# A change to a kernel

A Trainium2 kernel in raw Bass. Each change is traced through the code before it is run; then its result is given, and at the end why.

## The inputs

From the reference program:

~~~python
D_MODEL = 1024
BATCH = 1
SEQ = 1024
DEPTH = 1
D_MIX = 2 * D_MODEL
D_POOL = D_MIX // 2
D_MLSTM = D_MIX - D_POOL
POOL_WINDOWS = (2, 4, 8, 16)
N_POOL_GROUPS = len(POOL_WINDOWS)
POOL_GROUP_DIM = D_POOL // N_POOL_GROUPS
N_HEADS = 4
HEAD_DIM = D_MLSTM // N_HEADS
QKV_BLOCK = 4
N_QKV_BLOCKS = D_MLSTM // QKV_BLOCK
CONV_WIDTH = 5
CHUNK = 128
N_DIRS = 2
EPS = 1e-6
NEG_INF = -1e30
D_MIX_2 = D_MODEL
HEAD_DIM_2 = 64
W_A = D_MIX_2 // 4
W_B = D_MIX_2 // 4
W_C = D_MIX_2 - W_A - W_B
N_HEADS_A = W_A // HEAD_DIM_2
N_Q_HEADS = W_C // HEAD_DIM_2
GQA_GROUP = 4
N_KV_HEADS = N_Q_HEADS // GQA_GROUP
KV_W = N_KV_HEADS * HEAD_DIM_2
CONV_WIDTH_2 = 31
CONV_PAD = CONV_WIDTH_2 // 2
WINDOW = 128
BLOCK = 128
N_BUCKETS = 32
MAX_DISTANCE = 128
LN_EPS = 1e-5
NEG_INF_2 = -1e30
DEEPNORM_ALPHA = (2 * DEPTH) ** 0.25
DEEPNORM_BETA = (8 * DEPTH) ** -0.25
SPLITS = (W_A, W_A, W_A,
          W_B, W_B, W_B,
          W_C, KV_W, KV_W, W_C)
_drawn_inputs = setup_inputs
def setup_inputs(seed=0):
    out = dict(first_inputs(seed))
    for name, value in second_inputs(seed + 1).items():
        if name != "x":
            out[name + "_2"] = value
    return out
def setup_inputs(seed=0):
    import zlib
    import numpy as np
    out = dict(_drawn_inputs(seed))
    spreads = {}
    factors = {'conv_b': 3.953,
     'ln_in_b_2': 2.77,
     'gmlp_ln_g_2': 8.0,
     'gmlp_ln_b_2': 53.043,
     'b_spatial_2': 6.273,
     'conv_b_2': 8.0,
     'conv_ln_g_2': 8.0,
     'conv_ln_b_2': 39.963,
     'attn_sink_2': 64.0,
     'rel_bias_2': 5.475,
     'post_ln_b_2': 2.737}
    for name, (base, spread) in spreads.items():
        noise = np.random.default_rng([zlib.crc32(name.encode()), seed]).standard_normal(out[name].shape)
        drawn = base * np.exp(spread * noise) if base else spread * noise
        out[name] = __import__('jax').numpy.asarray(drawn.astype(out[name].dtype))
    for name, factor in factors.items():
        out[name] = (out[name] * factor).astype(out[name].dtype)
    return out
~~~

## The kernel

This version passes the check below. Parts that the changes do not touch are left out, as marked.

~~~python
from contextlib import ExitStack
import numpy as np
import concourse.bass as bass
from concourse import mybir
F32 = mybir.dt.float32
F32R = mybir.dt.float32r
ALU = mybir.AluOpType
ACT = mybir.ActivationFunctionType
AX_X = mybir.AxisListType.X
P = 128
S = 1024
D = 1024
NT = S // P
KT = D // P
HALF = 512
CW = 256
# ... lines 17 to 22 left out
NH = 4
HD = 256
TAPS = 5
NU = NH * NT * 2
ROWS = 2 * NH * NT
AUG = HD + 1
# ... lines 29 to 33 left out
RELS = 512
BAND = 3 * P
V_G, V_PS, V_CB, V_MH, V_SK, V_CW = 0, 8, 16, 24, 32, 40
# ... lines 37 to 40 left out
V_LG = V_GB + 2
V_LB = V_LG + 2
V_N = V_LB + 2
# ... lines 44 to 47 left out
def shape_constants():
# ... lines 49 to 61 left out
    hot = np.zeros((33, RELS), np.float32)
# ... lines 63 to 82 left out
def build(nc, I, out):
# ... lines 84 to 86 left out
    for _, _, layout in plan:
        first.append(first[-1] + size[layout])
    NCH = len(plan)
    W_POOL, W_OP, W_MX, W_MZ, W_OM, W_2 = 0, 8, 12, 16, 20, 24
# ... lines 91 to 113 left out
    nm_t = nc.dram_tensor("nmax", [ROWS, P], F32)
# ... lines 115 to 117 left out
    with ctx:
        def sb(name, shape, dt=F32):
            return ctx.enter_context(nc.sbuf_tensor(name, shape, dt))
        def region(kb4, *groups):
            found = []
            for group in groups:
                with ExitStack() as tmp:
                    found += [tmp.enter_context(nc.sbuf_tensor(n, s, t)) for n, s, t in group]
            sb(f"pad_{groups[0][0][0]}", [P, kb4])
            return found
        def sem(name):
            return ctx.enter_context(nc.semaphore(name))
        wraw = sb("wraw", [P, KT, CW])
# ... lines 131 to 144 stand in the diff
            [("glu", [P, 2, GPAD], F32), ("_h", [P, 6 * S - 2 * GPAD - 4], F32), ("agb", [P, 2, S], F32)],
        )
        xr, yp_hi, um, ym_hi, x2_hi, res = region(
# ... lines 148 to 157 left out
        def y2(j, part):
            if j < 4:
                return y2a[:, (j + 2) % 4, part, :]
            return (y2b, y2c)[j // 2 - 2][:, j % 2, part, :]
        (_k, vrow, vrow2, junk, relst, hot,
# ... lines 163 to 169 stand in the diff
         _a, wsr, wsT, sg, bb, bsb,
         pog, pob) = region(
            8976,
            [("_k", [P, 4 * XPAD], F32), ("vrow", [V_CW2, P], F32), ("vrow2", [V_N - V_CW2, P], F32), ("junk", [P, D], F32),
             ("relst", [8, RELS], F32), ("hot", [33, RELS], F32)],
            [("px", [P, 2, XPAD], F32), ("pta", [P, XPAD], F32), ("ptb", [P, XPAD], F32),
             ("sz", [P, 2, S], F32), ("yr", [P, 2, HALF], F32), ("pw", [P, 2, 2, CW], F32)],
            [("hst", [P, 2, NT, CW], F32)],
            [("cva", [P, 2, S], F32), ("mzs", [P, 2, HALF], F32), ("bd", [P, KT, P], F32),
# ... lines 179 to 185 stand in the diff
             ("rpc", [ROWS, 4], F32), ("rms8", [36, 4, NT], F32), ("rn", [ROWS, ROWS], F32)],
            [("hm", [P, 2, NT, CW], F32), ("gob", [P, D], F32), ("lgb", [P, D], F32), ("lbb", [P, D], F32),
             ("sqj", [P, HALF], F32)],
            [("kA", [P, S], F32), ("kB", [P, S], F32), ("vt", [P, NT, P], F32), ("qT2", [P, 2, S], F32),
             ("rbias", [P, 4, BAND], F32), ("sp", [P, 2, 2, SPW], F32), ("pT", [P, 2, BAND], F32)],
            [("_a", [P, 5 * S], F32), ("wsr", [P, 4, P], F32), ("wsT", [P, 4, P], F32), ("sg", [P, 2, HALF], F32),
             ("bb", [P, 2, P], F32), ("bsb", [P, 2, P], F32)],
            [("pog", [P, D], F32), ("pob", [P, D], F32)],
# ... lines 194 to 199 stand in the diff
        relw = sb("relw", [33, 8])
        VT = sb("VT", [P, V_N])
        wn = sb("wn", [P, 3, KT, 4])
        gbias = sb("gbias", [P, 2, 8])
        ones = sb("ones", [P, P])
# ... lines 205 to 207 left out
        rs = sb("rs", [P, NT])
        bn = sb("bn", [P, NT, 2, 6])
        mv = sb("mv", [P, NT, 2])
        den = sb("den", [P, 2, 2])
        sink = sb("sink", [P, 8])
        nsink = sb("nsink", [P, 8])
# ... lines 214 to 219 stand in the diff
        wide = [ctx.enter_context(nc.psum_tensor(f"wide{m}", [P, S], F32)) for m in range(2)]
# ... lines 221 to 233 stand in the diff
            "a_p a_pT a_cg a_y2hi a_vt a_out "
            "g_init g_bd g_bdh g_br g_P g_kw g_ymul g_ymlo g_gob g_xh g_out g_part g_nm g_sk"
        ).split()
# ... lines 237 to 239 left out
        def unit(n):
            h, p, d = n // 16, n % 16 // 2, n % 2
            ck = p if d == 0 else NT - 1 - p
            return h, p, d, ck, d * 32 + h * 8 + ck
# ... lines 244 to 250 stand in the diff
            return (2 * (n // 4) + n % 2, n % 4 // 2) if n >= 12 else (n // 2, n % 2)
        def yt_last(i):
            return hc0[:, 2 * i:2 * i + 2, :].rearrange("p a b -> p (a b)")
        def smz_last(i):
            return qT0[:, i // 2, (i % 2) * HALF:(i % 2 + 1) * HALF]
# ... lines 256 to 265 left out
        def y_tile(n):
# ... lines 267 to 269 left out
            g, hf, p, _ = piece(n - 8)
            return gated[g][:, p, hf * HALF:(hf + 1) * HALF], 4 + 2 * g + p, hf
        @block.sync
        def _(sp_):
# ... lines 274 to 289 left out
            rows = [("norm_in_g", 0), ("pool_scale", 0), ("conv_b", 0), ("mh_norm_w", 0), ("skip_w", 0)]
# ... lines 291 to 347 left out
            for n in range(16):
# ... lines 349 to 354 left out
                if n == 9:
                    sp_.wait_ge(s["v_r"], 1)
                    for d in range(2):
                        for a in range(2):
                            sp_.dma_start(rms8[32 * d:32 * d + 4, a, :],
                                          rp[32 * d:32 * d + 32, a:a + 1]
                                          ).then_inc(s["l_am"], 16)
                if n == 11:
# ... lines 363 to 372 stand in the diff
                if n == 0:
                    sp_.wait_ge(s["t_gate"], 1)
                    sp_.wait_ge(s["a_c"], KT)
                elif n <= 12:
                    sp_.wait_ge(s["g_ymul"], n)
                if n == 12:
                    sp_.wait_ge(s["t_inter"], 3 * 14)
                dst = smzb[:, :] if n < 12 else smz_last(n - 12)
                j, nh = head_quarter(n)
# ... lines 382 to 387 stand in the diff
            sp_.wait_ge(s["g_ymlo"], 16)
            sp_.dma_start(hm[:, 0, :, :], hpool_d[:, :, 2 * CW:3 * CW]).then_inc(s["l_h2"], 16)
            sp_.dma_start(gob[:, :], I["norm_out_g"].partition_broadcast(P)).then_inc(s["l_ln"], 16)
            sp_.dma_start(lgb[:, :], I["ln_in_g_2"].partition_broadcast(P)).then_inc(s["l_ln"], 16)
            sp_.dma_start(lbb[:, :], I["ln_in_b_2"].partition_broadcast(P)).then_inc(s["l_ln"], 16)
            wt(W_OM + 3)
            sp_.wait_ge(s["v_h2"], 2 * NT)
# ... lines 395 to 397 left out
            for t in range(NT):
                sp_.wait_ge(s["v_xh"], t + 1)
                if t < LATE:
                    sp_.wait_ge(s["g_xh"], t + 1)
                sp_.dma_start(res_d[:, t, :], h2[:, t, :]).then_inc(s["o_sp0" if t < 3 else "o_sp1"], 16)
            wt(W_AV)
            sp_.wait_ge(s["a_ss2"], 2 * NT)
            sp_.dma_start(wsr[:, :, :], I["w_spatial_2"][0].rearrange("h i j -> i h j")).then_inc(s["l_rows2"], 16)
            for h in range(4):
                sp_.dma_start(bsb[64 * (h % 2):64 * (h % 2) + 64, h // 2, :],
                              I["b_spatial_2"][0, h].partition_broadcast(64)).then_inc(s["l_rows2"], 16)
# ... lines 409 to 452 left out
        def _(g_):
            def split(w):
                g_.wait_ge(s["l_wraw"], 16 * (w + 1))
                if w != W_2:
                    if w >= 2:
                        g_.wait_ge(s["t_gemm"], done(w - 2))
                    g_.tensor_copy(whi[w % 2][:, :, :], wraw[:, :, :]).then_inc(s["w_hi"], 1)
                g_.wait_ge(s["w_hi"], w + 1)
                g_.tensor_tensor(wlo[w % 2][:, :, :], wraw[:, :, :], whi[w % 2][:, :, :].bitcast(F32),
                                 ALU.subtract).then_inc(s["w_lo"], 1)
# ... lines 463 to 477 left out
            for n in range(3):
                if n:
                    g_.wait_ge(s["t_bt"], 2 * n)
# ... lines 481 to 483 left out
            def heads_blocks(h):
                if h:
                    g_.wait_ge(s["t_hw"], 12 * h)
                else:
                    g_.wait_ge(s["o_mz0"], 128)
                    g_.wait_ge(s["o_mz1"], 128)
                for m in range(2):
                    expand(bdh[:, m, :], 2, 2 * h + m).then_inc(s["g_bdh"], 1)
            def weighted_keys(n):
                _, p, d, ck, r = unit(n)
                h = n // 16
                if p < NT - 1:
                    m = upd_of(h, p, d)
                    if m >= 2:
                        g_.wait_ge(s["t_upd"], m - 1)
# ... lines 499 to 540 stand in the diff
            split(W_OM)
            heads_blocks(0)
            g_.wait_ge(s["l_mask"], 16)
            masked(0)
            split(W_OM + 1)
            for h in range(NH):
# ... lines 547 to 553 stand in the diff
                g_.wait_ge(s["l_ln"], 48)
                g_.wait_ge(s["a_ss2"], NT * half + t + 1)
                sl = slice(half * HALF, (half + 1) * HALF)
                g_.tensor_tensor(h2[:, t, sl], h2[:, t, sl], gob[:, sl], ALU.mult).then_inc(s["g_gob"], 1)
            def offset(t, scaled, row, name):
                g_.wait_ge(s[scaled], t + 1)
                g_.tensor_tensor(h2[:, t, :], h2[:, t, :], row[:, :], ALU.add).then_inc(s[name], 1)
# ... lines 561 to 572 left out
            g_.wait_ge(s["o_sp0"], 48)
            g_.memset(glu[:, :, 0:PAD2], 0.0).then_inc(s["g_init"], 1)
            g_.memset(glu[:, :, PAD2 + S:GPAD], 0.0).then_inc(s["g_init"], 1)
# ... lines 576 to 580 left out
            def split_part(w, part):
# ... lines 582 to 588 left out
                ins = g_.tensor_tensor(wlo[w % 2][:, ks, :], wraw[:, ks, :], whi[w % 2][:, ks, :].bitcast(F32),
# ... lines 590 to 592 left out
            def sinks(x):
                g, _, p, _, _ = pair(x)
                g_.tensor_copy(sp[:, x % 2, :, BAND], nsink[:, 4 * g + 2 * p:4 * g + 2 * p + 2]
                               ).then_inc(s["g_sk"], 1)
            def scale_p(x):
                g, _, _, _, nb = pair(x)
# ... lines 599 to 625 left out
        def _(pe):
            last = {}
            def take(b, name, value):
                if b in last:
                    pe.wait_ge(s[last[b][0]], last[b][1])
                last[b] = (name, value)
                bank_of[name, value] = b
                return bank[b]
# ... lines 634 to 647 left out
            def group(w, i, hi, lo, name, value, between=None, ks=range(KT), ps=None):
                _, _, layout = plan[w]
# ... lines 650 to 681 left out
            pe.transpose(ps[:, V_CW2:V_N], vrow2[:, :], cst[0:V_N - V_CW2, C_ID:C_ID + V_N - V_CW2]
                         ).then_inc(s["t_vec"], 1)
            ring[1] = 1
            def turn_x(hf):
                for j in range(KT):
# ... lines 687 to 691 left out
                    mm.then_inc(s["t_x"], 1)
# ... lines 693 to 698 left out
            for g in range(4):
                for i in range(0 if g else 2, 4):
                    group(2 * g, i, u_hi, u_lo, "a_px", 4 * g + i + 1)
# ... lines 702 to 708 stand in the diff
                pe.wait_ge(s[f"l_pw{g % 2}"], 16 * (g // 2 + 1))
                for i in range(4):
# ... lines 711 to 716 left out
                    mm.then_inc(s["t_mix"], 1)
# ... lines 718 to 791 left out
            def headwise(h, i):
# ... lines 793 to 810 left out
                mm.then_inc(s["t_hw"], 1)
            def scores(h, b):
# ... lines 813 to 819 left out
                mm.then_inc(s["t_st"], 1)
            def turn_h(h, i):
                n = 4 * h + i
                mt, nh = head_quarter(n)[0] % 2, head_quarter(n)[1]
                pe.wait_ge(s["v_hn"], NT * (h + 1) if h < NH - 1 else NT * h + 4 * nh + 4)
# ... lines 825 to 832 left out
            def units(h):
                q, v = qTs[h % 2], vs[h % 2]
# ... lines 835 to 848 stand in the diff
                        ps = take((0, 4)[n % 2], "a_tmp", i + 1)
                        for k in range(2):
                            mm = pe.matmul(ps[:, 0:AUG], q[:, k, ck * P:(ck + 1) * P], Cst[:, d, k, :],
                                           start=(k == 0), stop=(k == 1))
                        mm.then_inc(s["t_inter"], 1)
# ... lines 854 to 860 left out
                    if h and n % 16 in TURN:
                        turn_h(h - 1, TURN[n % 16])
                    if h + 1 < NH:
                        for i in FILL.get(n % 16, ()) if n % 16 else ():
# ... lines 865 to 870 stand in the diff
                scores(0, b)
            pe.wait_ge(s["a_r"], 6)
            pe.wait_ge(s["v_r"], 4)
            ps = take(6, "v_cols", 1)
# ... lines 875 to 881 stand in the diff
            pe.wait_ge(s["g_ymlo"], 12)
            early = [group(W_OM, i, ym_hi, ym_lo, "v_h2", i + 1, ks=range(0, 6)) for i in range(4)]
            for i in range(2):
                turn_h(NH - 1, i)
# ... lines 886 to 889 left out
            pe.wait_ge(s["g_ymlo"], 14)
            def turn_x2(n):
                hf, j = n // 8, n % 8
                pe.wait_ge(s["v_xh"], 4 * hf + 4)
# ... lines 894 to 898 left out
            for i, (c, t) in enumerate(out_order()):
                if i == 4:
                    pe.wait_ge(s["g_ymlo"], 16)
# ... lines 902 to 980 left out
            def turn_p(x):
                _, _, _, _, nb = pair(x)
# ... lines 983 to 989 left out
            def weigh(x):
                g, _, _, lo, nb = pair(x)
# ... lines 992 to 1053 left out
        def filled(eng, t_name, t_value, name, value):
            eng.wait_ge(s[t_name], t_value)
            return bank[bank_of[name, value]]
        @block.vector
        def _(ve):
# ... lines 1059 to 1152 left out
            for j in range(KT):
# ... lines 1154 to 1160 left out
                for q in (0, 1, 3, 4):
                    sh = q - mid
                    a0, a1 = max(0, -sh), S - max(0, sh)
                    ins = ve.scalar_tensor_tensor(acc[:, a0:a1], um[:, j, a0 + sh:a1 + sh], tap(q), acc[:, a0:a1],
# ... lines 1165 to 1185 left out
            def rows_stage():
# ... lines 1187 to 1207 left out
                ve.wait_ge(s["l_am"], 64)
                for d, step in ((0, 1), (1, -1)):
                    r = slice(32 * d, 32 * d + 4)
                    chain(ve.tensor_tensor_scan(rms8[r, 2, ::step], rms8[r, 0, ::step], rms8[r, 1, ::step], 0.0,
# ... lines 1212 to 1218 stand in the diff
                ve.tensor_tensor(rb[:, :], nM[:, :], rb[:, :], ALU.subtract).then_inc(s["v_r"], 1)
            def decays():
# ... lines 1221 to 1224 left out
            def chunk_stats(h, n):
                ck = unit(n)[3]
                ve.wait_ge(s["v_h"], n + 1)
                ve.bn_stats(bn[:, ck, 0, :], hcs[h % 2][:, ck, :]).then_inc(s["v_bnv"], 1)
                stats[0] += 1
            def chunk_mean(n):
                ck = unit(n)[3]
                ve.wait_ge(s["v_bnv"], stats[0])
                ve.bn_aggr(mv[:, ck, :], bn[:, ck, 0, :]).then_inc(s["v_bnv"], 1)
                stats[0] += 1
# ... lines 1235 to 1240 stand in the diff
                                 ALU.subtract, ALU.mult).then_inc(s["v_hn"], 1)
            def mix_y(h, i):
                n = 4 * h + i
                j = V_MH + head_quarter(n)[0]
                if h == NH - 1:
# ... lines 1246 to 1248 left out
                    ve.scalar_tensor_tensor(y, ps[:, :], VT[:, j:j + 1], y, ALU.mult, ALU.add).then_inc(s["v_y1"], 1)
                    ve.wait_ge(s["v_y1"], 12 + 2 * i + 1)
                    ve.wait_ge(s["l_smz"], 16 * 16)
                    ve.tensor_tensor(y, y, smz_last(i), ALU.mult).then_inc(s["v_y1"], 1)
# ... lines 1253 to 1286 stand in the diff
                        sums = both[:, :, HD]
                        ve.wait_ge(s["v_tot"], n + 1)
# ... lines 1289 to 1293 left out
                        mark(ve.tensor_tensor(den[:, 0, :], den[:, 0, :], cols[:, 1, r0:r + 1:r - r0], ALU.max))
                        if p >= 5:
                            chunk_stats(h, n - 3)
# ... lines 1297 to 1302 stand in the diff
                            if p < NT // 2:
                                if m_ == 1 and e == 0 and h >= 2:
                                    ve.wait_ge(s["t_h"], 4 * (h - 1))
                                ins = ve.tensor_scalar(acc, both[:, e, 0:HD], den[:, 1, e:e + 1], None, ALU.mult)
                            else:
                                ve.wait_ge(s["v_h"], n - 1)
# ... lines 1309 to 1319 stand in the diff
                        for i in FILL.get(m_, ()):
                            if i >= 8:
# ... lines 1322 to 1326 left out
                ve.wait_ge(s["v_bnv"], stats[0])
                ve.tensor_scalar(v1_[:, :], mv[:, :, 1], EPS, None, ALU.add).then_inc(s["v_lnv"], 1)
            rows_stage()
            ve.wait_ge(s["o_mz0"], 128)
            ve.wait_ge(s["o_mz1"], 128)
# ... lines 1332 to 1338 stand in the diff
            for h in range(NH):
                units(h)
            roots(NH - 1)
# ... lines 1342 to 1347 left out
            def tile_norm(t, eps, value, gain, bias, done_name, late):
# ... lines 1349 to 1351 left out
                ve.tensor_scalar(v1_[:, t:t + 1], mv[:, t, 1:2], eps, None, ALU.add).then_inc(s["v_lnv"], 1)
# ... lines 1353 to 1356 left out
                if t < late:
                    ins = ve.tensor_scalar(h2[:, t, :], h2[:, t, :], rs[:, t:t + 1], None, ALU.mult)
                else:
                    ins = ve.scalar_tensor_tensor(h2[:, t, :], h2[:, t, :], rs[:, t:t + 1], bias[:, :],
# ... lines 1361 to 1370 left out
                tile_norm(t, v2_[:, t:t + 1], NT + NH + t + 1, lgb, lbb, "v_xh", LATE)
# ... lines 1372 to 1403 left out
            def conv2(q0, q1):
                for q in range(q0, q1):
                    for m in range(2):
                        src, acc = glu[:, m, q:q + S], wide[m][:, :]
                        w = VT[:, V_CW2 + 2 * q + m:V_CW2 + 2 * q + m + 1]
                        if q == 0:
                            ins = ve.tensor_scalar(acc, src, w, VT[:, V_CB2 + m:V_CB2 + m + 1], ALU.mult, ALU.add)
                        else:
                            ve.wait_ge(s["v_cv2"], 2 * q + m - 1)
                            dst = cacc[:, m, :] if q == TAPS2 - 1 else acc
                            ins = ve.scalar_tensor_tensor(dst, src, w, acc, ALU.mult, ALU.add)
# ... lines 1415 to 1419 left out
                ve.tensor_scalar(v1_[:, :], mv[:, :, 1], LN_EPS, None, ALU.add).then_inc(s["v_lnv"], 1)
# ... lines 1421 to 1464 left out
                    ve.tensor_tensor(src, src, sg[:, (n - 1) % 2, :], ALU.mult).then_inc(s["v_yab"], 1)
# ... lines 1466 to 1477 left out
            def pair_scores(x):
                g, n, p, _, nb = pair(x)
# ... lines 1480 to 1493 left out
            def gate_out(x):
                g, n, p, _, _ = pair(x)
# ... lines 1496 to 1547 left out
            def final_norm(t):
# ... lines 1549 to 1552 left out
                ve.tensor_scalar(v1_[:, t:t + 1], mv[:, t, 1:2], LN_EPS, None, ALU.add).then_inc(s["v_lnv"], 1)
# ... lines 1554 to 1557 left out
                ins = ve.reciprocal(rs[:, t:t + 1], sd[:, t:t + 1])
# ... lines 1559 to 1576 left out
        def _(ac):
# ... lines 1578 to 1587 left out
            def high_u(n):
                hf, j = n // 8, n % 8
                ps = filled(ac, "t_x", n + 1, "v_ulo", n + 1)
                ac.activation(u_hi[:, j, hf * HALF:(hf + 1) * HALF], ps[:, :], ACT.Copy,
                              scale=VT[:, V_G + j:V_G + j + 1]).then_inc(s["a_uhi"], 1)
# ... lines 1593 to 1603 left out
            ac.activation(whi[0][:, :, :], wraw[:, :, :], ACT.Copy).then_inc(s["w_hi"], 1)
# ... lines 1605 to 1614 left out
            for g in range(4):
                if g:
                    ac.wait_ge(s["t_mix"], 4 * g)
# ... lines 1618 to 1624 stand in the diff
                    ac.wait_ge(s["v_yr"], 4 * g)
                for i in range(4):
                    m, nh = i // 2, i % 2
                    ps = filled(ac, "t_gemm", first[2 * g + 1] + i + 1, "a_sz", 4 * g + i + 1)
# ... lines 1629 to 1655 left out
            for n in range(16):
# ... lines 1657 to 1676 left out
                if n == 9:
                    ac.wait_ge(s["v_rif"], 2)
                    ac.activation(rl[:, :], rl[:, :], ACT.Exp, scale=-1.0).then_inc(s["a_r"], 1)
                    ac.wait_ge(s["a_r"], 1)
                    ac.activation(rl[:, :], rl[:, :], ACT.Ln, bias=1.0).then_inc(s["a_r"], 1)
            def evac_features(h, i):
                if i == 0 and h >= 2:
                    ac.wait_ge(s["t_inter"], 14 * (h - 1))
                    ac.wait_ge(s["g_kw"], 14 * (h - 1))
# ... lines 1686 to 1695 left out
            def evac_scores(h, b):
                if h >= 2:
                    ac.wait_ge(s["g_P"], 16 * (h - 1))
                ps = filled(ac, "t_st", 2 * h + b + 1, "a_st", 2 * h + b + 1)
                ac.activation(STs[h % 2][:, 4 * b:4 * b + 4, :], ps[:, :].rearrange("p (c t) -> p c t", c=4), ACT.Copy
# ... lines 1701 to 1723 stand in the diff
                              scale=VT[:, V_SK + j:V_SK + j + 1]).then_inc(s["a_t1"], 1)
# ... lines 1725 to 1736 stand in the diff
                    _, p, d, _, r = unit(n)
# ... lines 1738 to 1745 stand in the diff
                        if n >= 4:
                            ac.wait_ge(s["v_h"], n - 3)
                        ac.activation(tmps[p % 2][:, d, :], ps[:, 0:AUG], ACT.Copy, scale=cols[:, 0, r:r + 1]
                                      ).then_inc(s["a_tmp"], 1)
                    if h == NH - 1 and m == 15:
                        for k in range(12, 16):
                            skip_part(k)
# ... lines 1753 to 1760 stand in the diff
                        for i in FILL.get(m, ()):
                            if i < 8:
# ... lines 1763 to 1771 stand in the diff
            ac.activation(r4[:, 0, :], nM[:, :], ACT.Exp, bias=rpc[:, 0:1]).then_inc(s["a_r"], 1)
            ac.activation(r4[:, 1, :], rb[:, :], ACT.Exp).then_inc(s["a_r"], 1)
            ac.activation(r4[:, 2, :], r4[:, 3, :], ACT.Exp, bias=rpc[:, 1:2]).then_inc(s["a_r"], 1)
            ac.activation(rpc[:, 2:3], rpc[:, 0:1], ACT.Exp, bias=rpc[:, 1:2]).then_inc(s["a_r"], 1)
            for b in range(2):
                evac_scores(0, b)
            ac.wait_ge(s["v_cols"], 1)
            for h in range(NH):
                units(h)
            ac.wait_ge(s["v_lnv"], NH)
# ... lines 1782 to 1784 left out
            def square_h(t, half=1):
                ac.wait_ge(s["v_h2"], 1 + out_order().index((2 * half + 1, t)))
# ... lines 1787 to 1790 left out
            def root_h(t):
                ac.wait_ge(s["v_lnv"], NH + t + 1)
# ... lines 1793 to 1888 left out
            for n in range(4):
                m, hf = n // 2, n % 2
                ps = filled(ac, "t_cv", 4 + n + 1, "a_cs", n + 1)
                ac.activation(gated[2][:, m, hf * HALF:(hf + 1) * HALF], ps[:, :], ACT.Silu,
                              scale=VT[:, V_LG + m:V_LG + m + 1], bias=VT[:, V_LB + m:V_LB + m + 1]
# ... lines 1894 to 1959 left out
~~~

## The check

Each version is built for the chip and then run in the instruction-level simulator with its race detector on. The run must end, and the outputs must be finite and agree with the reference within bounds. A version can fail by a data race, a semaphore race, a deadlock, NaN or inf, wrong values, a read of memory that it has not written, or a refusal by the build. The simulator fills memory that was never written with NaN and refuses most reads of bytes that still belong to an earlier tile.

## Change 1, to the kernel above

~~~diff
--- before.py
+++ after.py
@@ -131,14 +131,14 @@
         whi = [sb(f"whi{i}", [P, KT, CW], F32R) for i in range(2)]
         wlo = [sb(f"wlo{i}", [P, KT, CW], F32R) for i in range(2)]
         SL = KT * S
-        (u_hi, u_lo, qT0, qT1, kt0, kt1, v0, v1, ST0, ST1, Wb, brd, tmpj, smzb, h2, Q, y2a, _q, y2b, glu, _h, agb) = region(
+        (u_hi, u_lo, qT0, qT1, kt0, kt1, v0, v1, ST0, ST1, Wb, yt1, tmpj, smzb, h2, Q, y2a, _q, y2b, glu, _h, agb) = region(
             2 * SL,
             [("u_hi", [P, KT, S], F32R), ("u_lo", [P, KT, S], F32R)],
             [("qT0", [P, 2, S], F32), ("qT1", [P, 2, S], F32),
              ("kt0", [P, NT, HD], F32), ("kt1", [P, NT, HD], F32),
              ("v0", [P, NT, AUG], F32), ("v1", [P, NT, AUG], F32),
              ("ST0", [P, NT, P], F32), ("ST1", [P, NT, P], F32), ("Wb", [P, 2, P], F32),
-             ("brd", [P, 2, 2, P], F32), ("tmpj", [P, 2, AUG], F32),
+             ("yt1", [P, HALF], F32), ("tmpj", [P, 2, AUG], F32),
              ("smzb", [P, HALF], F32)],
             [("h2", [P, NT, D], F32), ("Q", [P, 4, NT * CW], F32)],
             [("y2a", [P, 4, 2, S], F32R), ("_q", [P, 2, NT * CW], F32), ("y2b", [P, 2, 2, S], F32R)],
@@ -163,7 +163,7 @@
          px, pta, ptb, sz, yr, pw,
          hst,
          cva, mzs, bd, bt, wg, ga,
-         hc0, Pm, kwb, bdh, Amat, hc1, Cst, tmpi, yt, gs, nM, cols,
+         hc0, Pm, kwb, bdh, Amat, hc1, Cst, tmpi, yt0, gs, nM, cols,
          rif, rl, rb, r4, rz, rp, rpc, rms8, rn,
          hm, gob, lgb, lbb, sqj,
          kA, kB, vt, qT2, rbias, sp, pT,
@@ -179,7 +179,7 @@
              ("bt", [P, 3, KT, P], F32), ("wg", [P, 24, 2, 8], F32), ("ga", [P, 16, 32], F32)],
             [("hc0", [P, NT, HD], F32), ("Pm", [P, 2, P], F32), ("kwb", [P, 2, HD], F32), ("bdh", [P, 2, P], F32),
              ("Amat", [P, KT, P], F32), ("hc1", [P, NT, HD], F32), ("Cst", [P, 2, 2, AUG], F32),
-             ("tmpi", [P, 2, AUG], F32), ("yt", [P, HALF], F32),
+             ("tmpi", [P, 2, AUG], F32), ("yt0", [P, HALF], F32),
              ("gs", [P, 2, 2, NH, NT], F32), ("nM", [ROWS, P], F32), ("cols", [P, 5, ROWS], F32)],
             [("rif", [ROWS, 2, P], F32), ("rl", [ROWS, P], F32), ("rb", [ROWS, P], F32),
              ("r4", [ROWS, 4, P], F32), ("rz", [ROWS, P], F32), ("rp", [ROWS, 2], F32),
@@ -194,6 +194,9 @@
         )
         hcs, tmps = (hc0, hc1), (tmpi, tmpj)
         gsum = cva[:, 0, :]
+        yts = (yt0, yt1)
+        def brd(q):
+            return wraw[:, q % 4, :].rearrange("p (d t) -> p d t", d=2)
         cst = sb("cst", [P, C_N])
         idn = cst[:, C_ID:C_ID + P]
         msk = sb("msk", [P, 2, P])
@@ -214,6 +217,7 @@
         nm = sb("nm", [P, 2, 2])
         v2_ = sb("v2_", [P, NT])
         ssb = sb("ssb", [P, NT])
+        nmr = sb("nmr", [P, NT])
         smx = sb("smx", [P, 2, 2])
         rcx = sb("rcx", [P, 2, 2])
         bank = [ctx.enter_context(nc.psum_tensor(f"bank{i}", [P, 512], F32)) for i in range(4)]
@@ -221,13 +225,13 @@
         bank += [wide[i // 2][:, i % 2 * 512:(i % 2 + 1) * 512] for i in range(4)]
         names = (
             "l_wraw l_cst l_mask l_hot l_rows l_wn l_gb l_wg l_pw0 l_pw1 l_xh0 l_xh1 l_h0 l_h1 l_h2 l_h3 "
-            "l_smz l_br0 l_br1 l_am l_mp l_ln l_rows2 l_rb0 l_rb1 l_kB l_po "
-            "o_rel o_band o_nm o_h0 o_h1 o_mz0 o_mz1 o_sp0 o_sp1 o_out "
+            "l_smz l_br0 l_br1 l_br2 l_br3 l_am l_ln l_rows2 l_rb0 l_rb1 l_kB l_po "
+            "o_rel o_band o_h0 o_h1 o_mz0 o_mz1 o_sp0 o_sp1 o_out "
             "w_hi w_lo "
-            "t_vec t_rel t_x t_gemm t_mix t_bt t_gate t_rows t_cols t_hw t_st t_upd t_inter "
+            "t_vec t_x t_gemm t_mix t_bt t_gate t_rows t_hw t_st t_upd t_inter "
             "t_intra t_h t_x2 t_sp t_cv t_vt t_sc t_pt t_pv "
             "v_chain v_vec v_var v_xn v_ulo v_px v_yr v_ylo v_hp v_glu v_conv v_gs v_r v_rif v_cols v_hw v_C "
-            "v_tot v_h v_hn v_y1 v_h2 v_lnv v_xh v_x2lo v_bnv v_ln2 v_ug v_sp v_yab v_cv2 v_s v_rc "
+            "v_tot v_h v_hn v_y1 v_h2 v_lnv v_nmr v_xh v_x2lo v_bnv v_ln2 v_ug v_sp v_yab v_cv2 v_s v_rc "
             "v_o v_cg v_pT v_y2lo v_r2 v_gain v_out "
             "a_rel a_ss a_sd a_uhi a_px a_sz a_yhi a_um a_c a_mz a_bt a_r a_hq a_st a_W a_tmp a_t1 "
             "a_ymhi a_ss2 a_x2hi a_q a_av a_wsT a_glu a_k a_f a_cs "
@@ -244,7 +248,9 @@
         def upd_of(h, p, d):
             return h * 14 + p * 2 + d
         FILL = {m: (m,) for m in range(12)}
-        TURN = {4: 0, 7: 1, 10: 2, 13: 3}
+        TURN = {4: 0, 7: 1, 10: 2, 12: 3}
+        GATE_MUL = {16 * h + m + 3: 4 * (h - 1) + i for h in range(1, NH) for m, i in TURN.items()}
+        GATE_LOW = {16 * h + m + 5: 4 * (h - 1) + i for h in range(1, NH) for m, i in TURN.items()}
         def feature_tile(w, i):
             return (i % 2, i // 2) if w in (W_POOL, W_BA, W_Q1) else (i // 2, i % 2)
         def head_quarter(n):
@@ -363,10 +369,10 @@
                     sp_.wait_ge(s["v_r"], 2)
                     for d in range(2):
                         sp_.dma_start(rpc[32 * d:32 * d + 32, 0:1],
-                                      rms8[32 * d:32 * d + 4, 3, :]).then_inc(s["l_mp"], 16)
+                                      rms8[32 * d:32 * d + 4, 3, :]).then_inc(s["l_am"], 16)
                 if n == 13:
                     sp_.wait_ge(s["v_r"], 3)
-                    sp_.dma_start(nm_t.ap(), nM[:, :]).then_inc(s["o_nm"], 16)
+                    sp_.dma_start(nm_t.ap(), nM[:, :]).then_inc(s["o_rel"], 16)
             sp_.wait_ge(s["o_mz0"], 128)
             sp_.wait_ge(s["o_mz1"], 128)
             for n in range(16):
@@ -382,6 +388,7 @@
                 sp_.dma_start(dst, smz_d[:, j, nh * HALF:(nh + 1) * HALF]).then_inc(s["l_smz"], 16)
             sp_.wait_ge(s["g_kw"], 3 * 14)
             sp_.dma_start(kt0[:, :, :], hpool_d[:, :, 0:CW]).then_inc(s["l_h0"], 16)
+            sp_.wait_ge(s["a_W"], NU)
             wt(W_OM + 2)
             sp_.wait_ge(s["t_h"], 16)
             sp_.dma_start(hm[:, 1, :, :], hpool_d[:, :, CW:2 * CW]).then_inc(s["l_h1"], 16)
@@ -499,42 +506,39 @@
                     g_.tensor_scalar(kwb[:, m % 2, :], kts[h % 2][:, ck, :], cols[:, 2, r:r + 1], 1.0,
                                      ALU.mult, ALU.mult).then_inc(s["g_kw"], 1)
             def masked(q):
-                g_.wait_ge(s[f"l_br{q % 2}"], 16 * (q // 2 + 1))
-                g_.tensor_tensor(brd[:, q % 2, :, :], brd[:, q % 2, :, :], msk[:, :, :], ALU.add
-                                 ).then_inc(s["g_br"], 1)
+                g_.wait_ge(s[f"l_br{q % 4}"], 16 * (q // 4 + 1))
+                g_.tensor_tensor(brd(q), brd(q), msk[:, :, :], ALU.add).then_inc(s["g_br"], 1)
             def gate_mul(n):
                 g_.wait_ge(s["v_y1"], n + 1)
                 g_.wait_ge(s["l_smz"], 16 * (n + 1))
-                g_.tensor_tensor(yt[:, :], yt[:, :], smzb[:, :], ALU.mult).then_inc(s["g_ymul"], 1)
+                y = yts[n % 2][:, :]
+                g_.tensor_tensor(y, y, smzb[:, :], ALU.mult).then_inc(s["g_ymul"], 1)
             def gate_low(n):
                 j, nh = head_quarter(n)
                 sl = slice(nh * HALF, (nh + 1) * HALF)
-                y = yt[:, :] if n < 12 else yt_last(n - 12)
+                y = yts[n % 2][:, :] if n < 12 else yt_last(n - 12)
                 g_.wait_ge(s["a_ymhi"], n + 1)
                 g_.tensor_tensor(ym_lo[:, j, sl], y, ym_hi[:, j, sl].bitcast(F32), ALU.subtract
                                  ).then_inc(s["g_ymlo"], 1)
             def units(h):
                 g_.wait_ge(s["a_hq"], 8 * (h + 1))
                 g_.wait_ge(s["v_cols"], 1)
-                weighted_keys(16 * h)
                 for n in range(16 * h, 16 * h + 16):
                     _, _, _, ck, _ = unit(n)
-                    m = n % 16
-                    if n % 2 == 0 and n < 62:
-                        masked(n // 2 + 1)
-                    if m < 15:
-                        weighted_keys(n + 1)
-                    if m == 0:
+                    if n % 16 == 0:
                         g_.wait_ge(s["a_st"], 2 * (h + 1))
                     g_.wait_ge(s["a_W"], n + 1)
                     if n >= 2:
                         g_.wait_ge(s["t_intra"], n - 1)
                     g_.tensor_tensor(Pm[:, n % 2, :], STs[h % 2][:, ck, :], Wb[:, n % 2, :], ALU.mult
                                      ).then_inc(s["g_P"], 1)
-                    if h and m - 1 in TURN:
-                        gate_mul(4 * (h - 1) + TURN[m - 1])
-                    if h and m - 2 in TURN:
-                        gate_low(4 * (h - 1) + TURN[m - 2])
+                    weighted_keys(n)
+                    if n % 2 == 0 and n < 62:
+                        masked(n // 2 + 1)
+                    if n in GATE_MUL:
+                        gate_mul(GATE_MUL[n])
+                    if n in GATE_LOW:
+                        gate_low(GATE_LOW[n])
             split(W_MX + 5)
             split(W_MX + 6)
             split(W_MX + 7)
@@ -547,7 +551,7 @@
                 if h + 1 < NH:
                     heads_blocks(h + 1)
                 units(h)
-            for n in range(4 * NH - 4, 4 * NH):
+            for n in range(4 * NH - 5, 4 * NH):
                 gate_low(n)
             split(W_OM + 2)
             def gain(t, half):
@@ -702,7 +706,7 @@
                 if g == 0:
                     pe.wait_ge(s["l_hot"], 32)
                     ps = ring_x("a_rel", 1)
-                    pe.matmul(ps[0:8, :], relw[:, :], hot[:, :], start=True, stop=True).then_inc(s["t_rel"], 1)
+                    pe.matmul(ps[0:8, :], relw[:, :], hot[:, :], start=True, stop=True).then_inc(s["t_vec"], 1)
                 for i in range(4):
                     group(2 * g + 1, i, u_hi, u_lo, "a_sz", 4 * g + i + 1)
                 pe.wait_ge(s["v_px"], 2 * g + 2)
@@ -835,14 +839,6 @@
                 pe.wait_ge(s["v_hw"], 4 * h + 4)
                 for n in range(16 * h, 16 * h + 16):
                     _, p, d, ck, r = unit(n)
-                    if p < NT - 1:
-                        m = upd_of(h, p, d)
-                        pe.wait_ge(s["g_kw"], m + 1)
-                        for k in range(2):
-                            ps = take(2 + k, "v_C", 2 * m + k + 1)
-                            mm = pe.matmul(ps[:, 0:AUG], kwb[:, m % 2, k * P:(k + 1) * P], v[:, ck, :],
-                                           start=True, stop=True)
-                        mm.then_inc(s["t_upd"], 1)
                     if p:
                         i = upd_of(h, p - 1, d)
                         pe.wait_ge(s["v_C"], 2 * i + 2)
@@ -865,6 +861,14 @@
                             headwise(h + 1, i)
                         if n % 16 in (12, 13):
                             scores(h + 1, n % 16 - 12)
+                    if p < NT - 1:
+                        m = upd_of(h, p, d)
+                        pe.wait_ge(s["g_kw"], m + 1)
+                        for k in range(2):
+                            ps = take(2 + k, "v_C", 2 * m + k + 1)
+                            mm = pe.matmul(ps[:, 0:AUG], kwb[:, m % 2, k * P:(k + 1) * P], v[:, ck, :],
+                                           start=True, stop=True)
+                        mm.then_inc(s["t_upd"], 1)
             for i in range(12):
                 headwise(0, i)
             for b in range(2):
@@ -875,7 +879,7 @@
             for n in range(4):
                 pe.transpose(ps[:, n * ROWS:(n + 1) * ROWS], r4[:, n, :], cst[0:ROWS, C_ID:C_ID + ROWS])
             pe.matmul(ps[:, 4 * ROWS:5 * ROWS], ones[0:ROWS, :], rn[:, :], start=True, stop=True
-                      ).then_inc(s["t_cols"], 1)
+                      ).then_inc(s["t_rows"], 1)
             del free[2:]
             for h in range(NH):
                 units(h)
@@ -1212,7 +1216,7 @@
                                                 ALU.max, ALU.add))
                 chain(ve.tensor_copy(rms8[0:4, 3, 1:NT], rms8[0:4, 2, 0:NT - 1]))
                 ve.tensor_copy(rms8[32:36, 3, 0:NT - 1], rms8[32:36, 2, 1:NT]).then_inc(s["v_r"], 1)
-                ve.wait_ge(s["l_mp"], 32)
+                ve.wait_ge(s["l_am"], 96)
                 chain(ve.tensor_scalar(nM[:, :], rl[:, :], rpc[:, 0:1], -1.0, ALU.max, ALU.mult))
                 chain(ve.tensor_copy(rpc[fw, 1:2], nM[fw, P - 1:P]))
                 chain(ve.tensor_copy(rpc[bw, 1:2], nM[bw, 0:1]))
@@ -1235,6 +1239,9 @@
             def roots(h):
                 ve.wait_ge(s["a_sd"], NT + h + 1)
                 chain(ve.reciprocal(rs[:, :], sd[:, :]))
+                if h < NH - 1:
+                    ve.scalar_tensor_tensor(nmr[:, :], mv[:, :, 0], -1.0, rs[:, :], ALU.mult, ALU.mult
+                                            ).then_inc(s["v_nmr"], 1)
             def norm_h(h, t):
                 hc = hcs[h % 2]
                 ve.tensor_scalar(hc[:, t, :], hc[:, t, :], mv[:, t, 0:1], rs[:, t:t + 1],
@@ -1253,34 +1260,40 @@
                     return
                 ps = filled(ve, "t_h", n + 1, "v_y1", n + 1)
                 ve.wait_ge(s["a_t1"], n + 1)
-                ve.scalar_tensor_tensor(yt[:, :], ps[:, :], VT[:, j:j + 1], yt[:, :], ALU.mult, ALU.add
+                y = yts[n % 2][:, :]
+                ve.scalar_tensor_tensor(y, ps[:, :], VT[:, j:j + 1], y, ALU.mult, ALU.add
                                         ).then_inc(s["v_y1"], 1)
+            def state(h, n):
+                _, p, d, ck, r = unit(n)
+                if p == NT - 1:
+                    return
+                m = upd_of(h, p, d)
+                if p:
+                    ve.wait_ge(s["t_inter"], upd_of(h, p - 1, d) + 1)
+                    ve.wait_ge(s["v_C"], 2 * m - 2)
+                elif h:
+                    ve.wait_ge(s["t_inter"], 14 * h)
+                for k in range(2):
+                    pu = filled(ve, "t_upd", m + 1, "v_C", 2 * m + k + 1)
+                    if p:
+                        ins = ve.scalar_tensor_tensor(Cst[:, d, k, :], Cst[:, d, k, :], cols[:, 4, r:r + 1],
+                                                      pu[:, 0:AUG], ALU.mult, ALU.add)
+                    else:
+                        ins = ve.tensor_copy(Cst[:, d, k, :], pu[:, 0:AUG])
+                    ins.then_inc(s["v_C"], 1)
             def units(h):
                 for n in range(16 * h, 16 * h + 16):
                     _, p, d, ck, r = unit(n)
                     m_ = n % 16
                     t = tmps[p % 2][:, d, :]
-                    if p < NT - 1:
-                        m = upd_of(h, p, d)
-                        if p:
-                            ve.wait_ge(s["t_inter"], upd_of(h, p - 1, d) + 1)
-                            ve.wait_ge(s["v_C"], 2 * m - 2)
-                        elif h:
-                            ve.wait_ge(s["t_inter"], 14 * h)
-                        for k in range(2):
-                            pu = filled(ve, "t_upd", m + 1, "v_C", 2 * m + k + 1)
-                            if p:
-                                ins = ve.scalar_tensor_tensor(Cst[:, d, k, :], Cst[:, d, k, :], cols[:, 4, r:r + 1],
-                                                              pu[:, 0:AUG], ALU.mult, ALU.add)
-                            else:
-                                ins = ve.tensor_copy(Cst[:, d, k, :], pu[:, 0:AUG])
-                            ins.then_inc(s["v_C"], 1)
                     ps = filled(ve, "t_intra", n + 1, "v_tot", n + 1)
                     if p:
                         ve.wait_ge(s["a_tmp"], upd_of(h, p - 1, d) + 1)
                         ve.tensor_tensor(t, ps[:, 0:AUG], t, ALU.add).then_inc(s["v_tot"], 1)
                     else:
                         ve.tensor_copy(t, ps[:, 0:AUG]).then_inc(s["v_tot"], 1)
+                    if d == 0:
+                        state(h, n)
                     if d:
                         r0 = unit(n - 1)[4]
                         both = tmps[p % 2]
@@ -1297,6 +1310,7 @@
                             chunk_stats(h, n - 2)
                         ve.wait_ge(s["v_chain"], count[0])
                         chain(ve.reciprocal(den[:, 1, :], den[:, 0, :]))
+                        state(h, n)
                         for e in range(2):
                             at = unit(n - 1 + e)[3]
                             acc = hcs[h % 2][:, at, :]
@@ -1309,11 +1323,8 @@
                                 ins = ve.scalar_tensor_tensor(acc, both[:, e, 0:HD], den[:, 1, e:e + 1], acc,
                                                               ALU.mult, ALU.add)
                             ins.then_inc(s["v_h"], 1)
-                    if h and m_ < 4:
-                        if m_ == 0:
-                            roots(h - 1)
-                        norm_h(h - 1, 2 * m_)
-                        norm_h(h - 1, 2 * m_ + 1)
+                    if h and m_ == 0:
+                        roots(h - 1)
                     if h and m_ in TURN:
                         mix_y(h - 1, TURN[m_])
                     if h + 1 < NH:
@@ -1332,7 +1343,7 @@
             decays()
             for i in range(4):
                 evac_tokens(0, i)
-            ps = filled(ve, "t_cols", 1, "v_cols", 1)
+            ps = filled(ve, "t_rows", 2, "v_cols", 1)
             ve.tensor_copy(cols[:, :, :], ps[:, 0:5 * ROWS].rearrange("p (q r) -> p q r", q=5)
                            ).then_inc(s["v_cols"], 1)
             ve.wait_ge(s["v_cols"], 1)
@@ -1618,7 +1629,7 @@
                 for i in range(0 if g else 2, 4):
                     pooled(g, i)
                 if g == 0:
-                    ps = filled(ac, "t_rel", 1, "a_rel", 1)
+                    ps = filled(ac, "t_vec", 2, "a_rel", 1)
                     ac.activation(relst[:, :], ps[0:8, :], ACT.Copy).then_inc(s["a_rel"], 1)
                     ac.wait_ge(s["o_rel"], 16)
                 else:
@@ -1701,23 +1712,25 @@
                               ).then_inc(s["a_st"], 1)
             def spread(q):
                 r0, r1 = unit(2 * q)[4], unit(2 * q + 1)[4]
-                if q >= 2:
-                    ac.wait_ge(s["a_W"], 2 * q - 2)
+                if q >= 4:
+                    ac.wait_ge(s["a_W"], 2 * q - 6)
+                else:
+                    ac.wait_ge(s["w_lo"], W_OM + 2)
                 rows = bass.AP(nm_t, r0 * P, [[0, P], [(r1 - r0) * P, 2], [1, P]])
-                ac.dma_start(brd[:, q % 2, :, :], rows).then_inc(s[f"l_br{q % 2}"], 16)
+                ac.dma_start(brd(q), rows).then_inc(s[f"l_br{q % 4}"], 16)
             def weight(n):
                 _, _, d, _, r = unit(n)
                 q = n // 2
                 ac.wait_ge(s["g_br"], q + 1)
                 if n >= 2:
                     ac.wait_ge(s["g_P"], n - 1)
-                ac.activation(Wb[:, n % 2, :], brd[:, q % 2, d, :], ACT.Exp, bias=cols[:, 3, r:r + 1]
+                ac.activation(Wb[:, n % 2, :], brd(q)[:, d, :], ACT.Exp, bias=cols[:, 3, r:r + 1]
                               ).then_inc(s["a_W"], 1)
             def skip_part(n):
                 j, nh = head_quarter(n)
-                y = yt[:, :] if n < 12 else yt_last(n - 12)
-                if 0 < n < 12:
-                    ac.wait_ge(s["g_ymlo"], n)
+                y = yts[n % 2][:, :] if n < 12 else yt_last(n - 12)
+                if 1 < n < 12:
+                    ac.wait_ge(s["g_ymlo"], n - 1)
                 if n == 12:
                     ac.wait_ge(s["t_h"], 12)
                 ac.activation(y, cc[:, j, nh * HALF:(nh + 1) * HALF], ACT.Copy,
@@ -1725,12 +1738,17 @@
             def high_y(n):
                 j, nh = head_quarter(n)
                 if n < 12:
-                    y = yt[:, :]
+                    y = yts[n % 2][:, :]
                     ac.wait_ge(s["g_ymul"], n + 1)
                 else:
                     y = yt_last(n - 12)
                     ac.wait_ge(s["v_y1"], 12 + 2 * (n - 12) + 2)
                 ac.activation(ym_hi[:, j, nh * HALF:(nh + 1) * HALF], y, ACT.Copy).then_inc(s["a_ymhi"], 1)
+            def norm_h(h, t):
+                hc = hcs[h % 2]
+                ac.wait_ge(s["v_nmr"], h + 1)
+                ac.activation(hc[:, t, :], hc[:, t, :], ACT.Identity, bias=nmr[:, t:t + 1], scale=rs[:, t:t + 1]
+                              ).then_inc(s["v_hn"], 1)
             def units(h):
                 weight(16 * h)
                 for n in range(16 * h, 16 * h + 16):
@@ -1738,8 +1756,8 @@
                     m = n % 16
                     if m < 15:
                         weight(n + 1)
-                    if n % 2 == 0 and n // 2 + 2 < NU // 2:
-                        spread(n // 2 + 2)
+                    if n % 2 and n // 2 + 4 < NU // 2:
+                        spread(n // 2 + 4)
                     if p:
                         i = upd_of(h, p - 1, d)
                         ps = filled(ac, "t_inter", i + 1, "a_tmp", i + 1)
@@ -1753,8 +1771,11 @@
                     if h and m == 0:
                         ac.wait_ge(s["v_lnv"], h)
                         root(sd[:, :], v1_[:, :])
-                    if h and m - 1 in TURN:
-                        high_y(4 * (h - 1) + TURN[m - 1])
+                    if h and m in (1, 2, 3):
+                        for t in {1: (0, 1), 2: (2, 3, 4), 3: (5, 6, 7)}[m]:
+                            norm_h(h - 1, t)
+                    if n in GATE_MUL:
+                        high_y(GATE_MUL[n])
                     if h and m + 1 in TURN:
                         skip_part(4 * (h - 1) + TURN[m + 1])
                     if h + 1 < NH:
@@ -1763,9 +1784,9 @@
                                 evac_features(h + 1, i)
                         if m in (12, 13):
                             evac_scores(h + 1, m - 12)
-            ac.wait_ge(s["o_nm"], 16)
-            spread(0)
-            spread(1)
+            ac.wait_ge(s["o_rel"], 32)
+            for q in range(4):
+                spread(q)
             for i in range(8):
                 evac_features(0, i)
             ac.wait_ge(s["v_r"], 3)
~~~

### Trace

1. The hunks, in order.
 - Region one: `brd` (2·2·128·4 = 2048 B) becomes `yt1` (512·4 = 2048 B). Region two: `yt` is renamed `yt0`.
 - `brd(q)` becomes a view of `wraw[:, q % 4, :]`; `yts` is added, and also `nmr`.
 - Semaphores: `l_br2`, `l_br3`, `v_nmr` are added; `l_mp`, `o_nm`, `t_rel`, `t_cols` fold into `l_am`, `o_rel`, `t_vec`, `t_rows`.
 - `TURN` has 12 for 13; `GATE_MUL` and `GATE_LOW` are new.
 - Sync: new semaphore names, and `a_W >= NU` before `wt(W_OM + 2)`.
 - GpSimd: four-slot `masked`, two-slot `y`, reordered `units`, tail from 4·NH−5.
 - TensorE: state updates move to the end of a unit; renamed increments.
 - VectorE: `state` moves, `nmr` is computed, `norm_h` for heads 0 to 2 leaves.
 - ScalarE: `spread` depth four with a `w_lo` wait, `norm_h` added, `high_y` rescheduled.

2. Layout. `yt1` has exactly the bytes of the old `brd`, so nothing behind it moves. `nmr` adds 32 bytes per partition. `brd(q)` has 256 elements per partition, which rearrange to [P, 2, 128]; the shape agrees with `msk` and with the DMA source.

3. Folded semaphores. `l_am`: four DMAs give 64, and the two `rpc` DMAs bring it to 96, issued only after `v_r >= 2`, which VectorE reaches after its wait for 64. `o_rel`: ScalarE waits for 16 for the first store and for 32 for both. `t_vec` reaches 1 at the vector transpose and 2 at the `relw` matmul, both on TensorE, whose matmuls complete in program order by the Trainium skill's TensorE page. `t_rows` reaches 2 at the final cols matmul if the omitted rows stage gives one, which the deciding lines leave out; the other names add up.

4. Gate schedule. `TURN` keys 4, 7, 10, 12 give `GATE_MUL` at offsets 7, 10, 13, 15 and `GATE_LOW` at 9, 12, 15, 17. For head 1 these are units 23, 26, 29, 31 and 25, 28, 31, 33. For head 3 the last low falls on 65, past 63; does index 11 go missing? The tail `range(4 * NH - 5, 4 * NH)` begins at 11 and picks it up, so `g_ymlo` still ends at 16.

5. Two `y` slots. `skip_part(2)` rewrites `yt0` and waits `g_ymlo >= 1`, so `gate_low(0)` is over. Does `skip_part(3)` at ScalarE unit 27 lock with GpSimd unit 28, where `gate_low(1)` stands? That GpSimd unit needs `a_W >= 29` (weight(28), issued at the start of ScalarE unit 27), `t_intra >= 27`, `t_upd >= 25` (TensorE unit 26), `l_br3 >= 64` (spread(15), ScalarE unit 23), and `a_ymhi >= 2` (ScalarE unit 26). None needs the blocked ScalarE instruction.

6. Norm on ScalarE. `roots` chains the reciprocal, then writes `nmr` and increments `v_nmr`. ScalarE waits `h + 1`, runs 2 + 3 + 3 = 8 tiles, and computes hc·rs − mean·rs. TensorE waits `v_hn >= 8(h+1)` before the turn. The next rewrite of `rs` and `nmr` follows VectorE's `t_h` waits in `mix_y`, which carry the `v_hn` ordering. That holds.

7. State updates. Unit 2, p = 1, m = 2: `t_inter >= 1`, `v_C >= 2`, and `t_upd >= 3`. Inter of unit 2 waits `v_C >= 2`, written by state(0). The p = 0 case of head 1 waits `t_inter >= 14`. `kwb` slot m % 2 waits `t_upd >= m - 1`. No slot is reused early.

8. `brd` in `wraw`. Who owns `wraw` when the first spread lands? `wraw` carries each weight chunk; `split(w)` waits `l_wraw`, reads `wraw`, and increments `w_lo` once. The plan sets W_OM = 20. By the w + 1 convention, `split(20)` brings `w_lo` to 21 and `split(21)` brings it to 22. The new line for q < 4 is `ac.wait_ge(s["w_lo"], W_OM + 2)`, a wait for 22, so ScalarE issues no spread until `split(W_OM + 1)` has finished. That protects the last weight read of `wraw`. The far end, `a_W >= NU` before `wt(W_OM + 2)`, waits for all 64 weight activations. Reuse within the four slots: spread(4) waits `a_W >= 2`, both readers of slot 0.

9. Does GpSimd reach `split(W_OM + 1)` while the spread is held? The lines between the two GpSimd hunks (base 541 to 546) are untouched: `split(W_OM)`, `heads_blocks(0)`, the `l_mask` wait, `masked(0)`, `split(W_OM + 1)`, then the head loop. The line offset of +4 is the same on both sides of this gap, so no line there moved. `masked(0)` begins with `g_.wait_ge(s["l_br0"], 16)`, from 16 * (0 // 4 + 1).

10. Who raises `l_br0`? Only `ac.dma_start(brd(q), rows).then_inc(s[f"l_br{q % 4}"], 16)`, first for q = 0, in the prologue `for q in range(4): spread(q)`. That DMA sits behind `w_lo >= 22`. At that moment `w_lo` is 21, because the increment to 22 belongs to `split(21)`, behind `masked(0)` on GpSimd's own in-order stream. Could q = 4 or 8 raise `l_br0` instead? Those are issued inside ScalarE's `units`, behind the same blocked prologue. Could another engine make the 22nd increment? The printed increments of `w_lo` stand in GpSimd's `split`; the early-chunk and `split_part` lines are partly omitted, but the count W_OM + 2 fits one increment per chunk. The circle is ScalarE spread(0) → `w_lo` 22 → GpSimd split(21) → masked(0) → `l_br0` 16 → spread(0).

11. Consequences. In the old version `spread(0)` waited on `o_nm` only, so `masked(0)` ahead of the split was harmless. Here ScalarE stops before `evac_features(0, ...)`, GpSimd stops at `masked(0)`, and TensorE and VectorE then starve on their results.

12. Weighing. The y slots, norms, state order and merged semaphores close on the printed lines. The cross wait of steps 9 and 10 depends on no timing and is met before the first mLSTM unit. The forecast is that the run never ends: ScalarE and GpSimd wait on each other, before any output is stored.

Verdict before the run: it deadlocks (chance of passing: 4 in 100).

### Result

The version deadlocked.

~~~text
DeadlockException: Deadlock detected!
simulate(): machine quiescent with 24 timeline(s) still parked — deadlock:
  core 0 I-11737: parked on SemWait { wait: SyncWait { sync_type: semaphore, id: 138, ant_name: Some("w_lo"), wait_mode: sem_ge_imm, wait_value: Some(22), wait_reg: None }, receive_overhead_ns: 4 }
  core 0 I-203: parked on SemWait { wait: SyncWait { sync_type: semaphore, id: 239, ant_name: Some("g_ymul"), wait_mode: sem_ge_imm, wait_value: Some(1), wait_reg: None }, receive_overhead_ns: 0 }
  core 0 I-4096: parked on SemWait { wait: SyncWait { sync_type: semaphore, id: 212, ant_name: Some("a_hq"), wait_mode: sem_ge_imm, wait_value: Some(1), wait_reg: None }, receive_overhead_ns: 29 }
  core 0 I-494: parked on SemWait { wait: SyncWait { sync_type: semaphore, id: 117, ant_name: Some("l_br0"), wait_mode: sem_ge_imm, wait_value: Some(16), wait_reg: None }, receive_overhead_ns: 35 }
[cut]
~~~

## Trying a fix

Step 10 found this circle. The parked `w_lo` wait for 22 is `spread(0)`; the parked `l_br0` wait for 16 is `masked(0)`, ahead of `split(W_OM + 1)`. The repair runs that split first, keeping the wait that guards `wraw`.

~~~diff
--- before.py
+++ after.py
@@ -546,6 +546,6 @@
             heads_blocks(0)
             g_.wait_ge(s["l_mask"], 16)
+            split(W_OM + 1)
             masked(0)
-            split(W_OM + 1)
             for h in range(NH):
                 if h + 1 < NH:
~~~

`split(W_OM + 1)` needs its weight load and earlier matmuls, neither of which depends on a spread: the Sync loop that waits for `g_ymul` has no weight load left before it. `w_lo` then reaches 22, the four spreads go out, and `masked(0)` gets `l_br0`. The first fault may have hidden another in the moved state updates, the ScalarE norm or the two `y` slots, whose printed waits close; left-out lines keep some risk. Chance of passing: 82 in 100.

The patched version passed the check.

The run confirms that the order of `masked(0)` and `split(W_OM + 1)` was the fault; the patched version was not run on a chip. The swap cures it and keeps the `w_lo` guard on `wraw`. The first mask addition can no longer precede that split, but its data cannot arrive earlier anyway. By the printed waits, the start of `units(0)` would also serve for `masked(0)`; that was not run. That the weight load of `split(W_OM + 1)` does not depend on a spread rested partly on left-out lines.

## Why change 1 failed

The deciding rule comes from the code: a stream runs in order, so a wait must not stand ahead of the increment on which its own release depends. Before the change `brd` lay outside `wraw` and `spread(0)` had no wait on the weight splits, so the mask could safely come first.

A chip would hang too: nothing can raise the two semaphores to the awaited counts, and the Trainium skill's page on debugging hangs names such an unsatisfiable set of waits first among the usual causes.

The trace in hindsight. The forecast was right. Step 10 decided it, on the order quoted in step 9 and the count in step 8. Step 10 left open whether an omitted line adds another `w_lo` increment; the wait still parked at 22 settles that none arrived. Step 3 rested on the left-out rows stage for `t_rows`; the failing run stopped before that value mattered, and the patched version passed with the same wait. Step 12 claimed too much when it said that the merged semaphores close on the printed lines, since for `t_rows` the first increment is not printed.

To carry over. When a buffer is moved into one that another stream still uses, and a wait for that use is added before the fill, check that the awaited increment does not stand, on any stream, behind a wait that depends on the fill.
